# A change to a kernel

A Trainium2 kernel in Tile. Each change is traced through the code before it is run; then its result is given, and at the end why.

## The inputs

From the reference program:

~~~python
D_MODEL = 1024
BATCH = 1
SEQ = 256
DEPTH = 2
GRID_W = 64
CTX_LEN = 256
HEAD_DIM = 64
ROPE_THETA = 10000.0
EPS = 1e-6
N_SUB = 3
N_MOD = 3 * N_SUB
D_FF = 2816
S5_WIDTH = D_MODEL // 2
S5_GROUP = 16
S5_GROUPS = S5_WIDTH // S5_GROUP
S5_STATE = 64
S5_MIN_STEP = 1e-3
S5_MAX_STEP = 1e-1
GA_HEADS = (D_MODEL // 2) // HEAD_DIM
GA_KV = GA_HEADS // 4
AB_IN = S5_WIDTH + (GA_HEADS + 2 * GA_KV) * HEAD_DIM
Q_BLOCK = 128
WIN_HEADS = D_MODEL // HEAD_DIM
WIN_KV = WIN_HEADS // 4
WINDOW = 128
WIN_BLOCK = 128
WIN_IN = (WIN_HEADS + 2 * WIN_KV) * HEAD_DIM
N_EVEN = (DEPTH + 1) // 2
N_ODD = DEPTH // 2
kernel_name = 'hybrid_s5_gqa_swa_macaron_dit'
_drawn_inputs = setup_inputs
def setup_inputs(seed: int = 0) -> dict:
    key = jax.random.key(seed)
    ks = iter(jax.random.split(key, 32))
    f32 = jnp.float32
    def nrm(shape, scale):
        return scale * jax.random.normal(next(ks), shape, f32)
    d = D_MODEL
    g, p, hh = S5_GROUPS, S5_STATE, S5_GROUP
    return {
        'x': nrm((BATCH, SEQ, d), 1.0),
        'c': nrm((BATCH, d), 1.0),
        'ctx': nrm((BATCH, CTX_LEN, d), 1.0),
        'c_ctx': nrm((d,), 1.0),
        'mod_w': nrm((DEPTH, d, N_MOD * d), 0.5 * d ** -0.5),
        'mod_b': nrm((DEPTH, N_MOD * d), 0.01),
        'norm_g': 1.0 + nrm((DEPTH, N_SUB, d), 0.02),
        'ffn_wg': nrm((DEPTH, 2, d, D_FF), d ** -0.5),
        'ffn_wu': nrm((DEPTH, 2, d, D_FF), d ** -0.5),
        'ffn_wd': nrm((DEPTH, 2, D_FF, d), D_FF ** -0.5),
        'w_out': nrm((DEPTH, d, d), d ** -0.5),
        'qk_norm': 1.0 + nrm((DEPTH, 2, HEAD_DIM), 0.02),
        'ab_w_in': nrm((N_EVEN, d, AB_IN), d ** -0.5),
        's5_lam_re': -0.5 + nrm((N_EVEN, 2, g, p), 0.01),
        's5_lam_im': jnp.pi * jnp.arange(p, dtype=f32) + nrm((N_EVEN, 2, g, p), 0.01),
        's5_b_re': nrm((N_EVEN, 2, g, p, hh), (2 * hh) ** -0.5),
        's5_b_im': nrm((N_EVEN, 2, g, p, hh), (2 * hh) ** -0.5),
        's5_c_re': nrm((N_EVEN, 2, g, hh, p), p ** -0.5),
        's5_c_im': nrm((N_EVEN, 2, g, hh, p), p ** -0.5),
        's5_log_step': jax.random.uniform(next(ks), (N_EVEN, 2, g), f32,
                                          math.log(S5_MIN_STEP), math.log(S5_MAX_STEP)),
        's5_d': nrm((N_EVEN, S5_WIDTH), 1.0),
        's5_glu_w': nrm((N_EVEN, 2, S5_WIDTH, S5_WIDTH), S5_WIDTH ** -0.5),
        'win_w_in': nrm((N_ODD, d, WIN_IN), d ** -0.5),
        'win_sink': nrm((N_ODD, WIN_HEADS), 0.5),
    }
def setup_inputs(seed=0):
    import zlib
    import numpy as np
    out = dict(_drawn_inputs(seed))
    spreads = {}
    factors = {'mod_b': 5.682,
     'norm_g': 8.0,
     'qk_norm': 8.0,
     's5_lam_re': 64.0,
     's5_lam_im': 37.736,
     's5_b_re': 51.808,
     's5_b_im': 53.976,
     's5_c_re': 53.112,
     's5_c_im': 55.536,
     's5_log_step': 42.336,
     'win_sink': 8.0}
    for name, (base, spread) in spreads.items():
        noise = np.random.default_rng([zlib.crc32(name.encode()), seed]).standard_normal(out[name].shape)
        drawn = base * np.exp(spread * noise) if base else spread * noise
        out[name] = jnp.asarray(drawn.astype(out[name].dtype))
    for name, factor in factors.items():
        out[name] = (out[name] * factor).astype(out[name].dtype)
    return out
~~~

## The kernel

This version passes the check below. Parts that the changes do not touch are left out, as marked.

~~~python
import math
from contextlib import ExitStack
import numpy as np
import concourse.bass as bass
import concourse.tile as tile
from concourse import mybir
from concourse._compat import with_exitstack
from concourse.masks import make_identity
F32 = mybir.dt.float32
F32R = mybir.dt.float32r
BF16 = mybir.dt.bfloat16
AF = mybir.ActivationFunctionType
# ... lines 13 to 17 left out
KT = D // 128
# ... lines 19 to 22 left out
CTX, LAT = 0, 1
SPAN = [slice(0, 256), slice(256, 512)]
NEG = -1e30
def raw_ap(t, offset, pattern):
    return bass.AP(tensor=t.tensor, offset=t.offset + offset, ap=[list(p) for p in pattern])
@with_exitstack
def hybrid_kernel(ctx: ExitStack, tc: tile.TileContext, x, c, ctx_in, c_ctx, mod_w, mod_b, norm_g, ffn_wg, ffn_wu,
# ... lines 30 to 32 left out
    V, S, G, T = nc.vector, nc.scalar, nc.gpsimd, nc.tensor
    dbg = dbg or {}
    def pool(name, bufs=1, **kw):
        return ctx.enter_context(tc.tile_pool(name=name, bufs=bufs, **kw))
# ... lines 37 to 43 left out
    LOG = (6,)
    LOG = [(("wkv", 1), ("wq", 0, 0), ("wq", 0, 1), ("wq", 1, 0), ("wq", 1, 1), ("wo1", 0), ("wo1", 1))[i] for i in LOG]
    DM = (5,)
    MB = 1
    AE = (1, 1)
    TN = 1
# ... lines 50 to 56 stand in the diff
    TLS = (3, 3)
    SF = (1, 1)
    SO = 1
    MA = 2
    MW = 2
# ... lines 62 to 68 stand in the diff
    WX = 1
    WS = 2
    PG = 1
    ST = (1, 1)
    WK0 = 7
    RM = {(0,2):1,(1,0):1,(2,0):1,(2,2):1,(3,2):1,(4,0):1}
    FL = (1, 3)
    SPL = (1, 1, 1, 1)
    LT = 0
    GT = 3
# ... lines 79 to 85 stand in the diff
    const = pool("const")
# ... lines 87 to 92 stand in the diff
    def ps(name, tag="mm", shape=(128, 512)):
# ... lines 94 to 99 stand in the diff
    V.memset(ones, 1.0)
    mhalf = const.tile([128, 1], F32, name="mhalf")
    V.memset(mhalf, -0.5)
    small = {}
# ... lines 104 to 119 left out
    for s_ in range(2):
# ... lines 121 to 126 left out
    def small_cols():
# ... lines 128 to 130 left out
        S.activation(silc[:, :, 0:2], colsA[:, 0:16].rearrange("p (s k) -> p k s", s=2), AF.Silu)
# ... lines 132 to 137 left out
    class Operand:
        def __init__(self, name):
            self.name, self.t = name, [None, None]
            for half in range(2):
                self.renew(half)
        def renew(self, half, dtype=F32R):
            n = "%s%d" % (self.name, half)
            self.t[half] = hpool.tile([128, 2, 4, 256], dtype, name=n, tag=n)
            return self.t[half]
        def __getitem__(self, ix):
            return self.t[ix[2] // 4][ix[:2] + (ix[2] % 4,) + ix[3:]]
    hh, hl = Operand("hh"), Operand("hl")
    def both(p):
        return p.rearrange("p (a b) -> p a b", a=2)
    def tokens(t):
        return t // 2, slice((t % 2) * 128, (t % 2 + 1) * 128)
    bg = []
    lo_q = []
    def tick(hold=False):
        for _ in range(1):
            if not hold:
                flush()
            for _ in range(lo_rate[0]):
                if lo_q:
                    lo_q.pop(0)[1]()
            for g in list(bg):
                if next(g, "end") == "end":
                    bg.remove(g)
    lo_rate = [2]
# ... lines 167 to 175 left out
            n += 1
        if g in bg:
            bg.remove(g)
    def split(dst_hi, dst_lo, src, eng=None):
# ... lines 180 to 185 stand in the diff
    def fetch():
        while st["fetched"] < len(plan) and st["fetched"] < st["released"] + RB:
            i = st["fetched"]
            kind, key, a, b, srcs = plan[i]
            raw = ring.tile([128, 2048], F32, name="raw", tag="raw", bufs=RB)
            rv = raw[:, 0:a * b].rearrange("p (a b) -> p a b", a=a)
            for dst, src in srcs(rv):
                nc.sync.dma_start(dst, src)
            raws[i] = rv
            st["fetched"] += 1
    def prep(upto):
        while st["prepped"] <= upto and st["prepped"] < st["fetched"]:
            i = st["prepped"]
            kind, key, a, b, srcs = plan[i]
# ... lines 200 to 220 stand in the diff
        while lo_q and lo_q[0][0] <= i:
            lo_q.pop(0)[1]()
    def run_mods(n=None):
        while st["cur"] < len(plan) and plan[st["cur"]][0] == "m" and n != 0:
            n = None if n is None else n - 1
            i = st["cur"]
            fetch()
            mod_chunk(plan[i][1], raws.pop(i))
            st["cur"] += 1
            st["released"] += 1
            fetch()
    def ahead():
        i = st["cur"]
        while i < len(plan) and plan[i][0] != "w":
            i += 1
        prep(i)
    def use_raw(key):
        fetch()
        i = next(i for i in raws if plan[i][1] == key)
        return raws.pop(i)
    def done_raw():
        st["released"] += 1
        fetch()
    def use(key, pre=True, mods=True):
        if mods:
            run_mods()
        while plan[st["cur"]][0] == "s":
            st["cur"] += 1
        i = st["cur"]
        assert plan[i][1] == key, (plan[i][1], key)
        fetch()
        prep(i)
        lo_done(i)
        st["cur"] += 1
        if pre:
            ahead()
        return prepped.pop(i)
    def w_spec(key, w, r0, nr, c0, ncol):
        plan.append(("w", key, nr, ncol, lambda rv: [
# ... lines 260 to 266 left out
    def spread(specs, mods):
# ... lines 268 to 270 left out
        for i, sp in enumerate(specs):
# ... lines 272 to 349 left out
    def mod_gen(l, js, alloc, width):
# ... lines 351 to 353 left out
        raw, ma = {}, {}
# ... lines 355 to 362 left out
        for i, (j, c0, k) in enumerate(items):
            load(i + ahead_)
            for s_ in streams[j]:
                if s_ == streams[j][0] or (k % 2 and width == 1024):
                    yield
                if k == 0:
                    ma[c0, s_] = alloc("ma", c0 * 2 + s_)
                    V.tensor_scalar(ma[c0, s_], raw[i], silc[:, k, s_:s_ + 1], None, op0=OP.mult)
                else:
                    V.scalar_tensor_tensor(ma[c0, s_], raw[i], silc[:, k, s_:s_ + 1], ma[c0, s_], op0=OP.mult, op1=OP.add)
            raw.pop(i)
            if k == KT - 1 and c0 == n - 1:
# ... lines 375 to 377 left out
                for s_ in streams[j]:
                    for g in range(4):
                        c1, o = divmod(g * 256, width)
                        T.matmul(pm[32 * g:32 * g + 32, 0:256], one2[:, s_], ma[c1, s_][:, o:o + 256],
                                 start=s_ == streams[j][0], stop=s_ == LAT, tile_position=(0, 32 * g))
# ... lines 383 to 386 left out
    def sq_part(d, s_):
        late = sq_late.setdefault(s_, [])
        if d == 0:
            acc[s_] = tt("acc%d" % s_, [128, 256], bufs=1)
            S.activation(acc[s_], xT[:, d, SPAN[s_]], AF.Square)
            return
        if len(late) == NLATE[s_]:
            G.tensor_add(acc[s_], acc[s_], late.pop(0))
        sq = tt("sq", [128, 256], tag="half", bufs=3)
        S.activation(sq, xT[:, d, SPAN[s_]], AF.Square)
        late.append(sq)
    def norm_gen(l, s, s_, wait=NW, lag=1):
# ... lines 399 to 402 left out
        for t in range(2):
            for i, a in enumerate(parts):
# ... lines 405 to 408 left out
        G.tensor_tensor(rr, rs, mhalf.to_broadcast([128, 2]), op=OP.pow)
# ... lines 410 to 415 left out
        for i in range(KT + lag):
            if i < KT:
                assert (l, 3 * s, i) in mod_done and (l, 3 * s + 1, i) in mod_done
                h[i] = tt("h", [128, 256], tag="hh2", bufs=3)
                V.scalar_tensor_tensor(h[i], xT[:, i, sl], m[:, l, 3 * s + 1, i, s_:s_ + 1], pn[:, 0:256],
                                       op0=OP.mult, op1=OP.mult)
                if lag == 0:
                    yield
            k = i - lag
            if k >= 0:
                b = m[:, l, 3 * s, k, s_:s_ + 1]
                S.activation(hh[:, s_, k], h[k], AF.Identity, bias=b)
                if k % 2 == 0 or lag == 0:
                    V.scalar_tensor_tensor(hl[:, s_, k], h[k], b, hh[:, s_, k].bitcast(F32), op0=OP.add, op1=OP.subtract)
                else:
                    G.tensor_add(h[k], h[k], b.to_broadcast([128, 256]))
                    G.tensor_sub(hl[:, s_, k], h[k], hh[:, s_, k].bitcast(F32))
                yield k
    class Norm:
        def __init__(self, l, s, streams=(CTX, LAT), wait=NW, lag=1):
            self.k = {s_: -1 for s_ in streams}
            self.g = {s_: self.run(l, s, s_, (wait[0] + (len(streams) == 2 and wait[0] > 0 and s_ == LAT), wait[1]), lag)
                      for s_ in streams}
        def run(self, l, s, s_, wait, lag):
            for k in norm_gen(l, s, s_, wait, lag):
# ... lines 441 to 449 stand in the diff
            while self.k[s_] < k:
                next(self.g[s_])
            if k == KT - 1 and self.g[s_] in bg:
                bg.remove(self.g[s_])
        def need_both(self, k):
            for s_ in (CTX, LAT):
                next(self.g[s_])
            for s_ in (CTX, LAT):
                self.need(s_, k)
    def residual(d, psrc, l, j, s_):
        if (l, j, d) not in mod_done:
            flush()
        assert (l, j, d) in mod_done
        sl = SPAN[s_]
        V.scalar_tensor_tensor(xT[:, d, sl], psrc, m[:, l, j, d, s_:s_ + 1], xT[:, d, sl], op0=OP.mult, op1=OP.add)
    def hidden_post(hid, pg, pu, w):
        sg = tt("sg", [128, 512], tag="full", bufs=3)[:, 0:w]
        S.activation(sg, pg, AF.Silu)
# ... lines 468 to 475 left out
    def ffn(l, i, nm, hid, nxt, whole=False):
        mj = 2 if i == 0 else 8
        halves = (None,) if whole else (CTX, LAT)
        for f0, n in FG:
            hidden = []
            for fp in range(f0 // 2, (f0 + n) // 2):
                pss = [ps("pu") for _ in range(4)]
                fsl = [slice(0, 128), slice(128, 256)]
                if fp == 0:
                    if whole:
                        if not SO:
                            run_mods(1)
                        for e in ST:
                            lo_q.pop(0)[1]((V, G)[e])
                        flush()
                        nm.need_both(0)
                        ahead()
                        nm.need_both(1)
                        lo_done(st["cur"])
# ... lines 495 to 498 left out
                    for k, z in steps if whole else ():
                        for s_ in (CTX, LAT):
                            nm.need(s_, k)
# ... lines 502 to 518 left out
                    for hi_ in () if whole else halves:
                        for zs in ((0, 1), (2, 3)):
                            if cu is None and zs[0] == 2:
                                cu = use(("u", l, i, fp), pre=False)
                            for k in range(KT):
                                nm.need(hi_, k)
                                for z in zs:
                                    w = cg if z < 2 else cu
                                    mm3(pss[z][:, SPAN[hi_]], (w[0][:, k, fsl[z % 2]], w[1][:, k, fsl[z % 2]]),
                                        (hh[:, hi_, k], hl[:, hi_, k]), k == 0, k == KT - 1)
                                if hi_ == CTX and zs[0] == 0 and k in FK:
# ... lines 530 to 532 left out
                            if hi_ == 1 and zs[0] == 0:
                                ahead()
                    if not whole:
                        rests = [hidden_post(hid, pss[z], pss[2 + z], 512) for z in range(2)]
                else:
                    rests = []
                    for half, key in enumerate("gu"):
                        w = use((key, l, i, fp))
                        for f in range(2):
                            z = half * 2 + f
                            for k in range(KT):
                                mm3(both(pss[z]), (w[0][:, k, fsl[f]], w[1][:, k, fsl[f]]), (hh[:, :, k], hl[:, :, k]),
# ... lines 545 to 553 left out
            if f0 < 18:
                for dp in range(4):
                    cd = use(("d", l, i, f0, dp))
                    pds = [ps("pd") for _ in range(2)]
                    def part(e, f):
                        es = slice(e * 128, (e + 1) * 128)
                        mm3(pds[e], (cd[0][:, f, es], cd[1][:, f, es]), hidden[f], f == 0, f == n - 1)
                    for e in range(2):
                        for f in range(n - 1 if dp == 0 else n):
                            part(e, f)
                        if dp and e == 0:
                            for s_ in (CTX, LAT):
# ... lines 566 to 571 left out
                    for e in range(2) if dp == 0 else (1,):
                        for s_ in (CTX, LAT):
                            residual(dp * 2 + e, pds[e][:, SPAN[s_]], l, mj, s_)
                    calm_tick()
            else:
# ... lines 577 to 582 stand in the diff
                def part(s_, d, fs):
                    cd = cds[d // 4]
                    es = slice((d % 4) * 128, (d % 4 + 1) * 128)
                    if (s_, d) not in pds:
                        pds[s_, d] = ps("pd")
                    for f in fs:
                        mm3(pds[s_, d][:, 0:256], (cd[0][:, f, es], cd[1][:, f, es]),
                            (hidden[f][0][:, SPAN[s_]], hidden[f][1][:, SPAN[s_]]), f == 0, f == n - 1)
                for d in range(LD):
                    part(CTX, d, range(n - 1))
                for o, (s_, d) in enumerate(order):
# ... lines 594 to 604 stand in the diff
                return nx
    def ffn_last(l, i, nm, hid, gB, xo):
        NP = DFF // 256
        accs = []
        def down(fp, hd):
# ... lines 610 to 612 left out
            order = [(f, t, slice(hf * 512, hf * 512 + 512)) for f in range(2) for t in range(2) for hf in range(2)]
            if fp == NP - 1:
                order = [(f, t, hs) for t in range(2) for hs in (slice(0, 512), slice(512, 1024)) for f in range(2)]
            for f, t, hs in order:
                tl = slice(t * 128, (t + 1) * 128)
# ... lines 618 to 626 left out
        for fp in range(NP):
# ... lines 628 to 630 left out
            fsl = [slice(0, 128), slice(128, 256)]
            if fp == 0:
                for half, key in enumerate("gu"):
                    w = use((key, l, i, fp))
                    for k in range(KT):
                        nm.need(LAT, k)
                        for f in range(2):
                            mm3(pu[f][:, half], (w[0][:, k, fsl[f]], w[1][:, k, fsl[f]]),
                                (hh[:, LAT, k], hl[:, LAT, k]), k == 0, k == KT - 1)
# ... lines 640 to 645 left out
            else:
                for half, key in enumerate("gu"):
                    w = use((key, l, i, fp))
                    for f in range(2):
                        for k in range(KT):
                            mm3(pu[f][:, half], (w[0][:, k, fsl[f]], w[1][:, k, fsl[f]]),
                                (hh[:, LAT, k], hl[:, LAT, k]), k == 0, k == KT - 1)
# ... lines 653 to 657 left out
            if prev is not None:
# ... lines 659 to 665 left out
    def attn_loads():
        nc.gpsimd.dma_start(gains, raw_ap(qk_norm, 0, [[0, 128], [1, 256]]).rearrange("p (l z d) -> p l z d", l=2, z=2))
        nc.gpsimd.dma_start(sinkb[:, 0], raw_ap(win_sink, 0, [[0, 128], [1, 16]]))
        nc.gpsimd.dma_start(rp, rope.rearrange("(t p) z -> p t z", p=128))
    def rope_tables(l):
        for z in range(2):
            for hf in range(2):
                hs = slice(hf * 32, hf * 32 + 32)
                ho = slice(32 - hf * 32, 64 - hf * 32)
# ... lines 675 to 677 left out
    masks = const.tile([128, 3, 128], BF16, name="masks")
    sinkb = const.tile([128, 2, 16], F32, name="sinkb")
    def win_masks():
# ... lines 681 to 686 left out
        G.tensor_copy(masks[:, 0:2], mf)
        G.tensor_copy(masks[:, 2], ident)
        G.tensor_scalar(sinkb[:, 1], sinkb[:, 0], -1.0, None, op0=OP.mult)
    scr = const.tile([128, 1], F32, name="scr")
    def warm(f):
        S.activation(scr, ones, f)
    def rope_from(psrc, nh, l, z, t, eng=V):
# ... lines 694 to 697 left out
        for h in range(nh):
            S.activation(sq[:, h * 64:(h + 1) * 64], pv[:, h], AF.Square, accum_out=ss[:, h:h + 1])
        y = tt("hy", [128, 512], tag="h", bufs=2)[:, 0:w].rearrange("p (h d) -> p h d", d=64)
        if t is None:
            V.tensor_mul(y, pv, gains[:, l, z, None, :].to_broadcast([128, nh, 64]))
        else:
            t2 = tt("ht2", [128, 512], tag="full", bufs=3)[:, 0:w].rearrange("p (h d) -> p h d", d=64)
            for hf in range(2):
                hs = slice(hf * 32, hf * 32 + 32)
                ho = slice(32 - hf * 32, 64 - hf * 32)
                V.tensor_mul(t2[:, :, hs], pv[:, :, ho], ropeS[:, z, None, t, hs].to_broadcast([128, nh, 32]))
            V.tensor_mul(y, pv, ropeC[:, z, None, t, :].to_broadcast([128, nh, 64]))
            eng.tensor_add(y, y, t2)
        return y, ss[:, 0:nh]
    ready = set()
    def q_gen(ap, psrc, l, t, qT, h0, tok, rq, lag=1, eng=V, wait=1, ce=V):
        y, ss = rope_from(psrc, 8, l, 0, t, eng)
        for _ in range(wait):
            yield
        G.tensor_scalar(ss, ss, 64.0 / HD, 64.0 * EPS, op0=OP.mult, op1=OP.add)
        G.tensor_tensor(rq[:, 0], ss, mhalf.to_broadcast([128, 8]), op=OP.pow)
# ... lines 719 to 725 stand in the diff
            yield
        for i0 in (0, 4):
            pt = ps("pqt", "tp")
            for i in range(4):
                T.transpose(pt[:, i * 128:(i + 1) * 128],
                            hls[i0 // 4][:, i].rearrange("p a d -> p (a d)").bitcast(F32), ident)
            S.copy(qT[:, h0 + i0:h0 + i0 + 4, tok], pt.rearrange("p (h q) -> p h q", h=4))
        ready.add(("q", l, h0, tok.start))
    def k_gen(ap, psrc, nh, l, t, kTh, kTl, tok, lag=(1, 1)):
        y, ss = rope_from(psrc, nh, l, 1, t)
        G.tensor_scalar(ss, ss, 1.0 / HD, EPS, op0=OP.mult, op1=OP.add)
        r = tt("hr", [128, nh])
        G.tensor_tensor(r, ss, mhalf.to_broadcast([128, nh]), op=OP.pow)
        for _ in range(lag[0]):
            yield
# ... lines 741 to 747 stand in the diff
            hls.append(hl)
        for _ in range(lag[1]):
            yield
        for i0 in range(0, nh, 2):
            pt = ps("pkt", "tp")
            for i in range(2):
                for z in range(2):
                    T.transpose(pt[:, (z * 2 + i) * 128:(z * 2 + i + 1) * 128],
                                hls[i0 // 2][:, i, 2 * z:2 * z + 2].rearrange("p a d -> p (a d)").bitcast(F32), ident)
# ... lines 757 to 763 stand in the diff
        def scores(u, kvl):
            qcol, kvp, hg0, nkb, msk = units[u]
            nk = nkb * 128
            kv = kvp * 2 + kvl
            l = 0 if sinkb is None else 1
            assert ("q", l, (kv * 4 + hg0) // 8 * 8, qcol.start) in ready
            assert all(("k", l, b * 128) in ready for b in range(nkb))
            scs = []
            mx = tt("mx", [128, 8], bufs=3)
            for i in range(2):
                h = kv * 4 + hg0 + i
                sc = ps("sc")
                T.matmul(sc[:, 0:nk], qT[:, h, qcol], kTh[:, kv, 0:nk], start=True, stop=False)
                if msk is not None:
                    T.matmul(sc[:, msk[1] * 128:(msk[1] + 1) * 128], mask[:, 2], mask[:, msk[0]], start=False, stop=False)
                T.matmul(sc[:, 0:nk], qT[:, h, qcol], kTl[:, kv, 0:nk], start=False, stop=True)
# ... lines 780 to 782 left out
        def softmax(u, kvl, prev):
            if (u, kvl) in state:
                qcol, kvp, hg0, nkb, msk = units[u]
                nk = nkb * 128
                scs, mx, _ = state[u, kvl]
                hs = slice((kvp * 2 + kvl) * 4 + hg0, (kvp * 2 + kvl) * 4 + hg0 + 2)
                rqu = rq[:, qcol.start // 128]
                V.tensor_mul(mx[:, 2:4], mx[:, 0:2], rqu[:, 1, hs])
                if sinkb is not None:
                    V.tensor_tensor(mx[:, 2:4], mx[:, 2:4], sinkb[:, 1, hs], op=OP.min)
                    G.tensor_add(mx[:, 4:6], mx[:, 2:4], sinkb[:, 0, hs])
# ... lines 794 to 800 stand in the diff
                    P.append(p)
                if sinkb is not None:
                    S.activation(sm[:, 2:4], mx[:, 4:6], AF.Exp)
                state[u, kvl] = [P, sm]
            if prev in state:
                P, sm = state[prev]
                nk = units[prev[0]][3] * 128
                if sinkb is not None:
                    V.tensor_add(sm[:, 0:2], sm[:, 0:2], sm[:, 2:4])
                V.reciprocal(sm[:, 4:6], sm[:, 0:2])
                for i in range(2):
                    if sinkb is None and i == 0:
                        S.activation(P[i][:, 0:nk], P[i][:, 0:nk], AF.Copy, scale=sm[:, 4:5])
                        continue
                    (G if i else V).tensor_scalar(P[i][:, 0:nk], P[i][:, 0:nk], sm[:, 4 + i:5 + i], None, op0=OP.mult)
        def transposes(u, kvl):
            P, sm = state[u, kvl]
            nkb = units[u][3]
            pts = pt_slots[pt_n[0] % len(pt_slots)]
            pt_n[0] += 1
            for i in range(2):
                pt = ps("ppt", "tp")
                for kb in range(nkb):
                    T.transpose(pt[:, kb * 128:(kb + 1) * 128], P[i][:, kb * 128:(kb + 1) * 128], ident)
                S.copy(pts[:, 0:nkb, i * 128:(i + 1) * 128], pt[:, 0:nkb * 128].rearrange("p (b q) -> p b q", b=nkb))
            state[u, kvl] = pts
        def values(u):
            qcol, kvp, hg0, nkb, msk = units[u]
# ... lines 829 to 834 left out
            for i in range(2):
                hi, lo = dst(u, i)
                V.tensor_copy(hi, po[:, i * 128:(i + 1) * 128])
                V.tensor_sub(lo, po[:, i * 128:(i + 1) * 128], hi.bitcast(F32))
        n = len(subs)
        l = 0 if sinkb is None else 1
        TL, dp, sf = TLS[l], DP[l], SF[l]
        for s_ in range(n + TL):
# ... lines 843 to 857 left out
    tab_d = dram.tile([2, 128, 2, 1024], F32, name="tab_d")
    tp_d = dram.tile([240, 512], F32, name="tp_d")
    u_d = dram.tile([512, 512], F32, name="u_d")
    def me_ap(blk, z):
# ... lines 862 to 869 stand in the diff
            t2, e2 = t if t2 is None else t2, e2 or e
            e.tensor_mul(orr, ar, br)
            e.tensor_mul(t, ai, bi)
            e.tensor_sub(orr, orr, t)
# ... lines 874 to 878 left out
        def out_dma(dst, src):
            late.append((dst, src))
# ... lines 881 to 883 left out
        rowsP = pt_("rowsP", [32, 3, 128], tag="ats", bufs=2)
        rowsS = pt_("rowsS", [64, 3, 128], tag="Et0")
        lsP = pt_("lsP", [32, 2])
        lsS = pt_("lsS", [64, 1])
        for i, src in enumerate((lam_re, lam_im)):
            dma(rowsP[:, i, :], src[0].rearrange("r (q a) p -> (r q) (a p)", a=2))
            for z in range(2):
                dma(rowsS[:, i, 64 * z:64 * z + 64], src[0].rearrange("r g p -> (r g) p"))
# ... lines 892 to 910 left out
        lam = pt_("lam", [128, 3, 96], tag="ks1")
# ... lines 912 to 916 left out
        s0 = pt_("s0", [128, 5, 96], tag="CT0")
        s1 = pt_("s1", [128, 5, 96], tag="CT1")
# ... lines 919 to 922 left out
        G.tensor_tensor(er, ee.to_broadcast(W), xr, op=OP.pow)
# ... lines 924 to 951 left out
        S.activation(sh, th, AF.Sin, scale=0.5)
# ... lines 953 to 955 left out
        V.tensor_scalar(cs, sh, 1.0, None, op0=OP.add)
# ... lines 957 to 1000 left out
        for i in range(5):
            if i % 2:
                yield
            nxt = [pt_("us%d%d" % (i, z), U32) for z in range(2)]
# ... lines 1005 to 1046 left out
        st = slice(32, 96)
# ... lines 1048 to 1059 left out
        for r in range(2):
# ... lines 1061 to 1084 left out
            for blk in range(8 + LAG):
# ... lines 1086 to 1108 left out
                if blk >= LAG:
# ... lines 1110 to 1116 left out
                    ats = pt_("ats", [128, 512], bufs=2)
# ... lines 1118 to 1215 left out
    def mixer_ab(nm, ap, nxt):
# ... lines 1217 to 1220 left out
        for s_ in (CTX, LAT):
# ... lines 1222 to 1263 left out
        def s5t(name, bufs=1):
# ... lines 1265 to 1313 left out
                s5["py"][qd] = ps("py", "ms")
# ... lines 1315 to 1339 left out
        def gelu(qp, jh):
# ... lines 1341 to 1348 left out
            hi, lo = (z.t[0][:, jh, 2 * qp:2 * qp + 2] for z in (hh, hl))
# ... lines 1350 to 1373 left out
        for ch, t in enumerate(MX):
            at_tick(t, mod_raw, ch)
        at_tick(AH, ahead)
# ... lines 1377 to 1390 left out
        kTh = ap.tile([128, 2, 512], F32R, name="kTh")
        kTl = ap.tile([128, 2, 512], F32R, name="kTl")
        v = ap.tile([128, 4, 128], F32, name="v")
        qT = ap.tile([128, 8, 512], F32R, name="qT", tag="big")
        ckv = use(("abkv",))
        for t in range(4):
            tk = slice(t * 128, (t + 1) * 128)
            pkv = ps("pkv")
            for k in range(KT):
                s_, tl = tokens(t)
                mm3(pkv[:, 0:256], (hh[:, s_, k, tl], hl[:, s_, k, tl]), (ckv[0][:, k], ckv[1][:, k]), k == 0, k == KT - 1)
            S.copy(v[:, t], pkv[:, 128:256])
            bg.append(k_gen(ap, pkv[:, 0:128], 2, 0, t - 2 if t >= 2 else None, kTh, kTl, tk))
# ... lines 1404 to 1408 left out
        rq = ap.tile([128, 4, 2, 8], F32, name="rq")
        cqs = {}
        for t in range(4):
            s_, tl = tokens(t)
            pq = ps("pq")
            for i in range(2):
# ... lines 1415 to 1417 left out
                for k in range(4):
                    kk = i * 4 + k
                    mm3(pq, (hh[:, s_, kk, tl], hl[:, s_, kk, tl]), (cq[0][:, k], cq[1][:, k]), kk == 0, kk == KT - 1)
                if i:
                    bg.insert(bg.index(sg_), q_gen(ap, pq, 0, t - 2 if t >= 2 else None, qT, 0, slice(t * 128, (t + 1) * 128), rq[:, t], QL[t]))
                tick()
        tick()
# ... lines 1425 to 1431 stand in the diff
        def wo(pd, cw, c0, k, s_, first, last):
            mm3(both(pd) if s_ is None else pd, [w[:, k % 4, c0:c0 + 128] for w in cw],
                [cat(z, slice(None) if s_ is None else s_, k) for z in range(2)], first, last)
        wA = use(("wo0", 1, 0))
# ... lines 1436 to 1442 left out
        for c2 in range(2):
            pz = [ps("pz", "tp" if z < 2 else "ms") for z in range(4)]
            for z in range(2):
                if c2 and z == 1:
                    ahead()
                for k in range(4):
                    if c2 and z and k == 2:
                        lo_done(len(plan))
                    for e in range(2):
                        fs = slice((c2 * 2 + e) * 128, (c2 * 2 + e + 1) * 128)
                        mm3(both(pz[e * 2 + z]), (cw[z][0][:, k, fs], cw[z][1][:, k, fs]), (hh[:, :, k], hl[:, :, k]),
                            k == 0, k == 3)
                tick()
            for e in range(2):
                ct = c2 * 2 + e
                sg = tt("sgm", [128, 512], tag="full", bufs=3)
                S.activation(sg, pz[e * 2 + 1], AF.Sigmoid)
# ... lines 1460 to 1466 left out
        for ks in ((0, 1), (2, 3)):
            for d in range(4):
                for k in ks:
                    wo(pds[d], wB, d * 128, k, None, False, k == 3)
                if ks[0]:
                    for s_ in (CTX, LAT):
                        residual(d, pds[d][:, SPAN[s_]], 0, 5, s_)
                        sq_part(d, s_)
# ... lines 1475 to 1480 stand in the diff
            tick()
        for s_ in (CTX, LAT):
            pl = []
            for d in range(4, KT):
                pl.append(ps("pwo")[:, 0:256])
# ... lines 1486 to 1499 stand in the diff
        w = win_w_in[0]
        for i in range(2):
            w_spec(("wkv", i), w, 512 * i, 4, 1024, 512)
        for hf in range(2):
            for i in range(2):
                w_spec(("wq", hf, i), w, 512 * i, 4, hf * 512, 512)
        for dp in range(4):
            def srcs(rv, cs_=slice(dp * 256, (dp + 1) * 256)):
# ... lines 1508 to 1515 left out
    def mixer_win(nm, ap, nxt):
        kTh = ap.tile([128, 4, 512], F32R, name="kTh1")
        kTl = ap.tile([128, 4, 512], F32R, name="kTl1")
        v = ap.tile([128, 4, 256], F32, name="v1")
        qT = ap.tile([128, 16, 256], F32R, name="qT1")
        rq = ap.tile([128, 2, 2, 16], F32, name="rq1")
        ckv = [use(("wkv", 0), pre=MW == 0 or WA == 0)]
        pk = [ps("pkv1") for _ in range(4)]
        for s_ in (CTX, LAT):
            for kk in range(KT):
                nm.need(s_, kk)
                if kk == 4 and s_ == CTX:
                    ckv.append(use(("wkv", 1), pre=False))
                for t in (0, 1) if s_ == CTX else (2, 3):
                    tl = tokens(t)[1]
                    mm3(pk[t], (hh[:, s_, kk, tl], hl[:, s_, kk, tl]), (ckv[kk // 4][0][:, kk % 4], ckv[kk // 4][1][:, kk % 4]),
                        kk == 0, kk == KT - 1)
                if s_ == CTX and kk in WK:
                    run_mods(1)
                if s_ == CTX and kk == WA:
                    ahead()
                if s_ == LAT and kk == 3:
                    ahead()
                tick()
            for t in (0, 1) if s_ == CTX else (2, 3):
                S.copy(v[:, t], pk[t][:, 256:512])
                bg.append(k_gen(ap, pk[t][:, 0:256], 4, 1, t - 2 if t >= 2 else None, kTh, kTl,
                                slice(t * 128, (t + 1) * 128), KL[s_]))
        for hf in range(2):
            pq = [ps("pq1") for _ in range(2)]
            for i in range(2):
                cq = use(("wq", hf, i))
                for t in range(2):
                    tl = tokens(t)[1]
                    for k in range(4):
                        kk = i * 4 + k
                        mm3(pq[t], (hh[:, LAT, kk, tl], hl[:, LAT, kk, tl]), (cq[0][:, k], cq[1][:, k]), kk == 0, kk == KT - 1)
                    if i == 1:
                        bg.append(q_gen(ap, pq[t], 1, t, qT, hf * 8, slice(t * 128, (t + 1) * 128),
                                        rq[:, t, :, hf * 8:hf * 8 + 8], KL[2 + hf][t],
                                        (V, G)[QE[hf * 2 + t]], SPL[hf * 2 + t],
                                        (V, None)[QC[hf * 2 + t]]))
                    if not (LT and hf and i and t):
                        tick()
        if WX:
            warm(AF.Exp)
        units = [(slice(qt * 128, (qt + 1) * 128), kvp, hg0, 4, (0, 3) if qt == 0 else (1, 2))
# ... lines 1563 to 1569 stand in the diff
            for e in range(2):
                d = dp * 2 + e
                pd = ps("pwo1")
                for k in range(KT):
                    mm3(pd[:, 0:256], (cw[0][:, k, fsl[e]], cw[1][:, k, fsl[e]]), (hh[:, LAT, k], hl[:, LAT, k]), k == 0, k == KT - 1)
                residual(d, pd[:, 0:256], 1, 5, LAT)
                sq_part(d, LAT)
# ... lines 1577 to 1585 left out
        nm = nxt()
        xo_part(0)
        next(nm.g[LAT])
        prep(st["cur"] + 1)
        xo_part(1)
        nm.need(LAT, KT - 1)
# ... lines 1592 to 1605 left out
    for l, i, j in ((0, 1, 8), (1, 0, None)):
        for n, sp in enumerate(ffn_specs(l, i)):
# ... lines 1608 to 1620 left out
    for t in range(4):
        xnat.append(ring.tile([128, 2048], F32, name="xnat", tag="whi" if t < 2 else "wlo", bufs=2))
# ... lines 1623 to 1626 left out
    for s_ in (CTX, LAT):
# ... lines 1628 to 1644 left out
    with tc.tile_pool(name="hid", bufs=1) as hid, tc.tile_pool(name="prep", bufs=1) as pp:
        nm = Norm(0, 0, wait=(0, 1), lag=0)
# ... lines 1647 to 1655 left out
        def nxt():
# ... lines 1657 to 1663 left out
    with tc.tile_pool(name="mix0", bufs=1) as ap:
        nm = mixer_ab(nm, ap, Norm(0, 2))
    dump("x1")
    with tc.tile_pool(name="hid2", bufs=1) as hid:
        def nxt(s_, tables=None):
# ... lines 1669 to 1676 left out
    with tc.tile_pool(name="mix1", bufs=1) as ap:
        nm, pxs = mixer_win(nm, ap, lambda: Norm(1, 2, (LAT,), wait=(0, 1)))
    dump("x4")
    with tc.tile_pool(name="hid3", bufs=1) as hid:
# ... lines 1681 to 1716 left out
    for i, (shape, dtype) in enumerate(_OUTS):
# ... lines 1718 to 1722 left out
~~~

## The check

Each version is built for the chip and then run in the instruction-level simulator with its race detector on. The run must end, and the outputs must be finite and agree with the reference within bounds. A version can fail by a data race, a semaphore race, a deadlock, NaN or inf, wrong values, a read of memory that it has not written, or a refusal by the build. The simulator fills memory that was never written with NaN and refuses most reads of bytes that still belong to an earlier tile. Tile gives a tile its slot at its first write; tiles of one tag take their slots in the order in which the code first writes them, while other ready work may be reordered; a deadlock over slots is found when the kernel is built.

## Change 1, to the kernel above

~~~diff
--- before.py
+++ after.py
@@ -50,7 +50,7 @@
     TG = 0
     ML = 1
     CN = 1
-    NLATE = (1, 2)
+    NLATE = (1, 3)
     WU = 0
     MX = ()
     DP = (0, 0)
@@ -62,7 +62,7 @@
     AB1 = 6
     WA = 2
     IL = 0
-    NW = (1, 1)
+    NW = (0, 2)
     LD = 3
     KC = 0
     QC = (0, 1, 0, 0)
@@ -79,7 +79,6 @@
     GN = 1
     AH = 26
     KL = ((3, 7), (1, 2), (2, 3), (1, 1))
-    PB = (8, 6)
     TBB = 3
     SB = 1
     ctx.enter_context(tc.manual_schedule())
@@ -87,6 +86,7 @@
     resid = pool("resid")
     hpool = pool("hpool")
     ring = pool("ring")
+    xw = pool("xw")
     tmp = pool("tmp")
     psum = pool("psum", space=PSUM)
     dram = pool("dram", space=DRAM)
@@ -94,6 +94,11 @@
         return psum.tile(list(shape), F32, name=name, tag=tag, bufs={"mm": 4, "tp": 2, "ms": 2}[tag])
     def tt(name, shape, tag=None, bufs=2, dtype=F32):
         return tmp.tile(list(shape), dtype, name=name, tag=tag or name, bufs=bufs)
+    xn = [0]
+    def xt_(name, shape, dtype=F32, i=None):
+        if i is None:
+            i = xn[0] = (xn[0] + 1) % 8
+        return xw.tile(list(shape), dtype, name=name, tag="x%d" % i)
     ident = const.tile([128, 128], F32, name="ident")
     make_identity(nc, ident)
     ones = const.tile([128, 1], F32, name="ones")
@@ -180,6 +185,7 @@
         (S.copy if eng is None else eng.tensor_copy)(dst_hi, src)
         V.tensor_sub(dst_lo, src, dst_hi.bitcast(F32))
     RB = 3
+    FIRST = (("abu", 0), ("g", 0, 1, 0), ("g", 1, 0, 0), ("wkv", 0), ("g", 1, 1, 0))
     plan = []
     st = {"cur": 0, "fetched": 0, "released": 0, "prepped": 0}
     raws, prepped = {}, {}
@@ -200,21 +206,35 @@
             if kind != "w":
                 st["prepped"] += 1
                 continue
-            hi = ring.tile([128, 2048], F32R, name="whi", tag="whi", bufs=2)
-            lo = ring.tile([128, 2048], F32R, name="wlo", tag="wlo", bufs=2)
             n = a * b
             raw = raws.pop(i)
-            v = [t[:, 0:n].rearrange("p (a b) -> p a b", a=a) for t in (hi, lo)]
-            np_ = 4 if lo_rate[0] == 1 else 2
-            for j in range(np_):
-                js = slice(j * a // np_, (j + 1) * a // np_)
-                S.copy(v[0][:, js], raw[:, js])
-                lo_q.append((i, lambda eng=G if key in LOG else V, js=js, v=v, raw=raw, a=a: lo_part(js, v, raw, a, eng)))
+            if key in FIRST:
+                assert n == 2048
+                np_ = 4
+                v = [Pieces(z, a, b) for z in ("fhi", "flo")]
+                pieces = list(zip(v[0].t, v[1].t))
+            else:
+                hi = ring.tile([128, 2048], F32R, name="whi", tag="whi", bufs=2)
+                lo = ring.tile([128, 2048], F32R, name="wlo", tag="wlo", bufs=2)
+                v = [t[:, 0:n].rearrange("p (a b) -> p a b", a=a) for t in (hi, lo)]
+                np_ = 4 if lo_rate[0] == 1 else 2
+                pieces = [[t[:, j * a // np_:(j + 1) * a // np_] for t in v] for j in range(np_)]
+            for j, (ph, pl_) in enumerate(pieces):
+                src = raw[:, j * a // np_:(j + 1) * a // np_]
+                S.copy(ph, src)
+                lo_q.append((i, lambda eng=G if key in LOG else V, ph=ph, pl_=pl_, src=src, last=j == np_ - 1:
+                             lo_part(ph, pl_, src, last, eng)))
             prepped[i] = v
             st["prepped"] += 1
-    def lo_part(js, v, raw, a, eng):
-        eng.tensor_sub(v[1][:, js], raw[:, js], v[0][:, js].bitcast(F32))
-        if js.stop == a:
+    class Pieces:
+        def __init__(self, name, a, b):
+            self.n = a // 4
+            self.t = [xt_(name, [128, a // 4, b], F32R, 2 * j + (name == "flo")) for j in range(4)]
+        def __getitem__(self, ix):
+            return self.t[ix[1] // self.n][(ix[0], ix[1] % self.n) + ix[2:]]
+    def lo_part(ph, pl_, src, last, eng):
+        eng.tensor_sub(pl_, src, ph.bitcast(F32))
+        if last:
             st["released"] += 1
             fetch()
     def lo_done(i):
@@ -441,9 +461,6 @@
                 if k is not None:
                     self.k[s_] = k
                 yield
-        def push(self, s_):
-            if 0 <= self.k[s_] < KT - 1:
-                self.need(s_, self.k[s_] + 1)
         def start(self, s_):
             bg.append(self.g[s_])
         def need(self, s_, k):
@@ -577,6 +594,7 @@
                 cds = [use(("d", l, i, f0, dp), pre=dp == 0) for dp in range(2)]
                 nx = nxt()
                 lo_rate[0] = 1
+                ahead()
                 order = [(s_, d) for hf in range(2) for s_ in (CTX, LAT) for d in range(4 * hf, 4 * hf + 4)] if IL else \
                     [(s_, d) for s_ in (CTX, LAT) for d in range(KT)]
                 pds = {}
@@ -594,11 +612,9 @@
                     part(s_, d, (n - 1,) if o < LD else range(n))
                     residual(d, pds.pop((s_, d))[:, 0:256], l, mj, s_)
                     sq_part(d, s_)
-                    if s_ == LAT and d == 3:
-                        ahead()
+                    if s_ == LAT and d == 5:
+                        prep(st["cur"] + 1)
                     tick()
-                    if s_ == LAT:
-                        nx.push(CTX)
                     if d == KT - 1:
                         nx.start(s_)
                 lo_rate[0] = 2
@@ -719,7 +735,7 @@
         G.tensor_scalar(rq[:, 1], rq[:, 0], -1.0, None, op0=OP.mult)
         hls = []
         for i0 in (0, 4):
-            hl = ap.tile([128, 4, 2, 64], F32R, name="qhl", tag="qhl", bufs=2 if l == 0 else 4)
+            hl = ap.tile([128, 4, 2, 64], F32R, name="qhl", tag="qhl", bufs=2) if l == 0 else xt_("qhl", [128, 4, 2, 64], F32R)
             split(hl[:, :, 0], hl[:, :, 1], y[:, i0:i0 + 4], ce)
             hls.append(hl)
         for _ in range(lag):
@@ -741,7 +757,7 @@
         V.tensor_mul(y, y, r[:, :, None].to_broadcast([128, nh, 64]))
         hls = []
         for i0 in range(0, nh, 2):
-            hl = ap.tile([128, 2, 4, 64], F32R, name="khl", tag="P", bufs=PB[l])
+            hl = ap.tile([128, 2, 4, 64], F32R, name="khl", tag="khl", bufs=3) if l else xt_("khl", [128, 2, 4, 64], F32R)
             yy = y[:, i0:i0 + 2, None, :].to_broadcast([128, 2, 2, 64])
             (S.copy if KC & 1 + l else V.tensor_copy)(hl[:, :, 0:2], yy)
             V.tensor_sub(hl[:, :, 2:4], yy, hl[:, :, 0:2].bitcast(F32))
@@ -757,7 +773,7 @@
             S.copy(kTh[:, i0:i0 + 2, tok], pt[:, 0:256].rearrange("p (h q) -> p h q", h=2))
             S.copy(kTl[:, i0:i0 + 2, tok], pt[:, 256:512].rearrange("p (h q) -> p h q", h=2))
         ready.add(("k", l, tok.start))
-    def attention(ap, units, qT, rq, kTh, kTl, v, dst, pt_slots, mask=None, sinkb=None, pbufs=4):
+    def attention(ap, units, qT, rq, kTh, kTl, v, dst, pt_slots, mask=None, sinkb=None):
         subs = [(u, kvl) for u in range(len(units)) for kvl in range(2)]
         state = {}
         pt_n = [0]
@@ -794,7 +810,7 @@
                 sm = tt("smx", [128, 8], bufs=3)
                 P = []
                 for i in range(2):
-                    p = ap.tile([128, 512], F32, name="P", tag="P", bufs=pbufs)
+                    p = xt_("P", [128, 512])
                     S.activation(p[:, 0:nk], scs[i][:, 0:nk], AF.Exp, bias=mx[:, 2 + i:3 + i],
                                  scale=rqu[:, 0, hs.start + i:hs.start + i + 1],
                                  accum_out=sm[:, i:i + 1])
@@ -862,8 +878,16 @@
         return me_d[blk // 2][:, blk % 2].rearrange("p e b z n -> p (e b) z n")[:, :, z, :]
     rho8 = const.tile([128, 32], F32, name="rho8")
     def s5_prep(pp):
+        xi = {"CT0": 0, "CT1": 1, "ks0": 2, "ks1": 3, "Et0": 4, "Et1": 5}
+        na = [0]
         def pt_(name, shape, tag=None, bufs=1):
-            return pp.tile(list(shape), F32, name=name, tag=tag or name, bufs=bufs)
+            tag = tag or name
+            if tag == "ats":
+                na[0] += 1
+                return xt_(name, shape, F32, 6 + na[0] % 2)
+            if tag in xi:
+                return xt_(name, shape, F32, xi[tag])
+            return pp.tile(list(shape), F32, name=name, tag=tag, bufs=bufs)
         E = G
         def cmul(orr, oi, ar, ai, br, bi, t, e=None, t2=None, e2=None):
             e = e or E
@@ -1425,7 +1449,7 @@
         units = [(slice(qt * 128, (qt + 1) * 128), 0, hg0, 4 if qt >= 2 else 2, None) for qt in range(4) for hg0 in (0, 2)]
         attention(ap, units, qT, rq, kTh, kTl, v,
                   lambda u, i: tuple(z[:, u // 4, 4 + units[u][2] + i, tokens(u // 2)[1]] for z in (hh, hl)),
-                  [z[:, s_] for z in (hh.renew(0, F32), hl.renew(0, F32)) for s_ in (CTX, LAT)], pbufs=PB[0])
+                  [z[:, s_] for z in (hh.renew(0, F32), hl.renew(0, F32)) for s_ in (CTX, LAT)])
         gc = ap.tile([128, 2, 2, 4, 256], F32R, name="gc", tag="big")
         def cat(z, s_, k):
             return (hh, hl)[z][:, s_, k] if k >= 4 else gc[:, z, s_, k]
@@ -1475,6 +1499,7 @@
                 tick()
         wA = use(("wo0", 1, 1), pre=False)
         wB = use(("wo0", 0, 1), pre=False)
+        ahead()
         def finish(d, pd, s_):
             residual(d, pd, 0, 5, s_)
             sq_part(d, s_)
@@ -1486,14 +1511,12 @@
                 for k in range(4, 8):
                     wo(pl[-1], wA, (d - 4) * 128, k, s_, k == 4, False)
                 tick()
-            if s_ == LAT:
-                ahead()
             for d in range(4, KT):
                 for k in range(4):
                     wo(pl[d - 4], wB, (d - 4) * 128, k, s_, False, k == 3)
+                if s_ == LAT and d == 5:
+                    prep(st["cur"] + 1)
                 finish(d, pl[d - 4], s_)
-                if s_ == LAT:
-                    nxt.push(CTX)
             nxt.start(s_)
         return nxt
     def win_specs():
@@ -1563,7 +1586,7 @@
                  for kvp in range(2) for qt in range(2) for hg0 in (0, 2)]
         attention(ap, units, qT, rq, kTh, kTl, v,
                   lambda u, i: tuple(z[:, LAT, units[u][1] * 4 + units[u][2] + i, units[u][0]] for z in (hh, hl)),
-                  [ap.tile([128, 4, 256], F32, name="pts%d" % i) for i in range(4)], mask=masks, sinkb=sinkb, pbufs=PB[1])
+                  [ap.tile([128, 4, 256], F32, name="pts%d" % i) for i in range(4)], mask=masks, sinkb=sinkb)
         fsl = [slice(0, 128), slice(128, 256)]
         for dp in range(4):
             cw = use(("wo1", dp))
~~~

### Trace

1. The diff, hunk by hunk.
 - `NLATE` becomes (1, 3) and `NW` becomes (0, 2); `PB` is deleted.
 - Pool `xw` appears with tags `x0`..`x7`; no `bufs` is given, so each tag has one slot. `xt_` rotates `xn` modulo 8 or takes a fixed index.
 - `FIRST` names five weight chunks. In `prep` these become `Pieces`: four hi and four lo tiles of [128, a//4, b].
 - `lo_part` takes slices instead of `js`. `push` is removed, as are its two callers.
 - `ahead()` moves earlier in the last `ffn` group and in `mixer_ab`; `prep(st["cur"] + 1)` is added at d == 5.
 - `qhl`: layer 1 goes to `xt_`. `khl`: layer 0 goes to `xt_`, layer 1 gets its own tag `khl` with `bufs=3`.
 - `P` goes to `xt_`; `pbufs` is dropped. The `s5_prep` tags CT, ks, Et and ats move onto `x` slots.

2. Constants. Does `NLATE` = 3 overrun tag "half" with `bufs=3`? In `sq_part` the pop comes when `len(late) == 3`, before the next `sq` is written. That add on GpSimd reads the oldest tile and precedes the fourth write in code, so `sq`'s three slots suffice unless another user of "half" holds one. Those users are partly in left-out lines. No cycle is printed.

3. `Pieces`. For `wkv`, a=4 and b=512, so n=1 and each piece is [128, 1, 512] F32R, 2 KiB. `ckv[0][0][:, 2]` gives `t[2][(slice, 0)]`, a [128, 512] operand. For "g", a=8 and b=256, so n=2; `w[0][:, 5, fsl]` gives `t[2][:, 1, fsl]`. Indices agree. hi uses x0, x2, x4, x6 and lo uses x1, x3, x5, x7. Each is written whole by `S.copy(ph, src)` or `eng.tensor_sub(pl_, ...)` before a matmul, because `use` calls `lo_done(i)`. The lambda binds `ph`, `pl_`, `src` and `last` as defaults, so the loop variables are not captured late. Legal, and nothing is unwritten.

4. Rotating `P`. Each subunit writes two P tiles, so eight slots hold four subunits, the count `PB[0]` = 8 gave layer 0. Layer 1 goes from 6 to 8. The order of softmax and transposes stands in left-out lines; capacity does not fall there.

5. `khl` in layer 0. nh = 2, so each `k_gen` makes one tile; four generators make four tiles over eight rotating slots. The layer-0 `qhl` stays in `ap`, so no surplus shows.

6. `khl` in layer 1. `k_gen(ap, pk[t][:, 0:256], 4, 1, ...)` has nh = 4, so `for i0 in range(0, nh, 2)` makes two tiles per generator. After the CTX loop, generators t=0 and t=1 are both appended to `bg` with `KL[s_]` = `KL[0]` = (3, 7). How many tiles are alive before the first transpose?

7. Running the ticks by hand. `tick` steps every generator in `bg` once. LAT kk=0: both run `rope_from` and the pow, stopping at the first yield of `lag[0]`. kk=1 and kk=2: second and third yields. kk=3: t=0 writes khl #1 and #2 and stops at the first of seven yields; in the same tick t=1 writes #3 and #4. The transposes reading #1 come only after seven yields: kk=3, 4, 5, 6, 7, then the two wq ticks for i=0. The eighth step, at the tick of i=1, t=0, emits the transposes. So four tiles are alive and `bufs=3` offers three slots. Formerly the tag "P" had `PB[1]` = 6, which held all four.

8. Is the overrun only a delay? The fourth tile gets a slot at its first write, `V.tensor_copy(hl[:, :, 0:2], yy)` (`KC` = 0 selects V). That write must wait until #1 is released, meaning after its TensorE transposes. `tc.manual_schedule()` stands in the kernel, so every later V instruction waits behind it. The question is whether TensorE can reach the transposes of #1 without later V work.

9. Between kk=3 and those transposes TensorE is given LAT matmuls kk=4..7, then wq(0,0) matmuls, then `use(("wq", 0, 1))` and the i=1, t=0 matmuls, and only then the transposes. wq(0,1) is prepared by the `ahead()` inside `use(("wq", 0, 0))`, after kk=3; the `ahead()` at kk=3 reaches only wq(0,0). Its lo halves are `eng.tensor_sub(pl_, ...)` with `eng` = V, because `LOG` holds only index 6, `("wo1", 1)`. They are therefore on V behind the blocked copy. The wq(0,1) matmuls read those lo halves.

10. The cycle: V copy of khl #4 waits for the transposes of khl #1; these follow the wq(0,1) matmuls in TensorE's stream, which `tc.manual_schedule()` also keeps in the order of the code; the matmuls wait for `lo` of wq(0,1); that subtraction sits behind the V copy. Could reordering rescue it? Pulling `lo` ahead of the copy would need V out of FIFO order after emission, or the scheduler to move it; under the manual schedule the printed code gives no such move.

11. Remaining places. `need` still advances the CTX norms without `push`: `nm.need(s_, kk)` runs `next` until k is reached, so hh is written before its reads. In `s5_prep`, `ats` alternates x7 and x6, as two buffers did; liveness against `abu` pieces on x0..x7 depends on left-out lines. Space adds 8 × 2 KiB, with P and prep tags taken out; the total cannot be formed.

12. Weighing. Index, operand and lifetime checks closed elsewhere. The layer-1 `khl` tag holds three tiles where the lockstep generators keep four, and the waiting write stands ahead of V work that the releasing transposes need. The forecast is a slot deadlock, found at the build.

Verdict before the run: it deadlocks (chance of passing: 10 in 100).

### Result

The version deadlocked.

~~~text
DeadlockException: Deadlock detected!
Tile sq_6373 (needed by I-6374, InstActivation from kernel.py::416) is waiting for a slot of tag 'half' of pool 'tmp' (bufs=3); all of that tag's slots are held by sq_6253, sq_6266, sq_6279.
Tile raw_6602 (needed by I-6603, InstDMACopy from kernel.py::199) is waiting for a slot of tag 'raw' (without tag= or offset=, a tile's tag is its name) of pool 'ring' (bufs=3); all of that tag's slots are held by raw_6211, raw_6287, raw_6331.
If the tiles on a line above must be live at the same time, raise bufs= for their tag or give some of them another tag.
  line 1742, in kernel: with tile.TileContext(nc) as tc:
~~~

## Trying a fix

`sq_6373` waits on "half", whose three slots hold `sq_6253`, `sq_6266`, `sq_6279`; the raw line likely follows from that stall. Step 2 counted one stream. In `mixer_ab`, `sq_part` alternates CTX and LAT: after d = 3, LAT keeps d = 1, 2, 3 because of `NLATE = (1, 3)`, and CTX keeps one. At d = 4, CTX's add frees its tile but LAT's third square has taken that slot. The new CTX square needs LAT's oldest add, which stands on GpSimd behind the next CTX add, reader of that very square. Four slots or two late LAT squares would repair it; the latter adds no space and avoids unseen users of "half". The same shortage exists in layer 1's `khl`: steps 6 to 10 count four live tiles against three.

~~~diff
--- before.py
+++ after.py
@@ -51,5 +51,5 @@
     ML = 1
     CN = 1
-    NLATE = (1, 3)
+    NLATE = (1, 2)
     WU = 0
     MX = ()
@@ -758,5 +758,5 @@
         hls = []
         for i0 in range(0, nh, 2):
-            hl = ap.tile([128, 2, 4, 64], F32R, name="khl", tag="khl", bufs=3) if l else xt_("khl", [128, 2, 4, 64], F32R)
+            hl = ap.tile([128, 2, 4, 64], F32R, name="khl", tag="khl", bufs=4) if l else xt_("khl", [128, 2, 4, 64], F32R)
             yy = y[:, i0:i0 + 2, None, :].to_broadcast([128, 2, 2, 64])
             (S.copy if KC & 1 + l else V.tensor_copy)(hl[:, :, 0:2], yy)
~~~

Two LAT squares plus one CTX square fit three slots, and CTX's add frees one before each new write. Four `khl` slots hold the CTX generators' tiles; the LAT generators' tiles can then wait for transposes whose weight halves are subtracted earlier. The extra slot costs 2 KiB per partition, and the space total cannot be formed. Rotating `x` slots shared by weight pieces, `qhl` and `P` may still hide a later deadlock, which keeps the chance moderate. Chance of passing: 70 in 100.

The patched version was refused by the build.

~~~text
ValueError: Not enough space for pool "mix1" with 60.25 kb per partition, max_allocated=0 in MemoryType.SB. There was 60.03125 kb per partition left
  Pool allocated at kernel.py:1700
  line 1743, in kernel: hybrid_kernel(tc, *args)
~~~

### A second try, on top of the first

The first try's `khl` patch fell short on space; the run never reached the deadlock check, so it settles neither slot count. The message is about pool "mix1": `kTh1` and `kTl1` take 8 KiB each, `v1` 4, `qT1` 16, `rq1` 0.25, the four `pts` tiles 16 and four `khl` tiles 8, together 60.25 against 60.03125 left. Three `khl` slots fit, but step 7's four live tiles remain. The `pts` tiles are first written in `attention`, whose assert on `ready` requires every key generator to have emitted its transposes. A repair can supply four `khl` slots without new bytes. The tags `pts0` to `pts3` do: each `pts` tile is 4 KiB and each `khl` 2 KiB. The index (`tok.start // 64 + i0 // 2`) modulo 4 gives the generators 0,1; 2,3; 0,1; 2,3.

~~~diff
--- before.py
+++ after.py
@@ -758,5 +758,5 @@
         hls = []
         for i0 in range(0, nh, 2):
-            hl = ap.tile([128, 2, 4, 64], F32R, name="khl", tag="khl", bufs=4) if l else xt_("khl", [128, 2, 4, 64], F32R)
+            hl = ap.tile([128, 2, 4, 64], F32R, name="khl", tag="pts%d" % ((tok.start // 64 + i0 // 2) % 4), bufs=1) if l else xt_("khl", [128, 2, 4, 64], F32R)
             yy = y[:, i0:i0 + 2, None, :].to_broadcast([128, 2, 2, 64])
             (S.copy if KC & 1 + l else V.tensor_copy)(hl[:, :, 0:2], yy)
~~~

Pool "mix1" falls to 52.25 KiB, under the 60.03125 left. The CTX generators get four separate slots; the LAT ones reuse them after transposes that need no later V work, and `pts` follows them all. Two late LAT squares keep "half" at three. New risks are a tag shared by tiles of different size and dtype, as "P" did before for dtype, and a later deadlock over the `x` slots that no run has yet reached. Chance of passing: 78 in 100.

The patched version passed the check.

The pass confirms that two late LAT squares fit "half" and that mix1 builds with `khl` on the `pts` tags; the patched version was not run on a chip. It cures the stall and gives up the change's longer `NLATE` delay and `khl`'s own tag. The `khl` hunk is not proven to be needed: no run had three `khl` slots beside the restored `NLATE`.

## Why change 1 failed

The rule is in the code: unread squares of both streams count against one tag, together with the square being written. Before the change, LAT kept two and CTX one, so each CTX add left a slot for its next square. The GpSimd order makes the excess a cycle rather than a delay, since `tc.manual_schedule()` keeps that engine's instructions in the order in which the code writes them. For `khl`, `PB[1]` = 6 had held the CTX generators' four tiles.

On a chip. The build stops while the instructions are being ordered, so no program exists and nothing reaches a chip.

The trace in hindsight. The outcome was reached by a wrong cause: steps 6 to 10 blame `khl`, while the message names tag 'half'.

Step 2 is false: "`sq`'s three slots suffice". It counted one stream. Its "No cycle is printed" is false too, since the order of both streams in `mixer_ab` is printed. Step 12's "lifetime checks closed elsewhere" fails with it.

The `khl` overrun holds on recount, but step 7 stops short: generators t=2 and t=3, with `KL[1]` = (1, 2), write four more tiles in the second wq tick, still ahead of the first transposes in the code. Whether three slots would deadlock was not run alone; the patched version gives `khl` four slots under the `pts` tags.

Steps 4 and 11 leaned on left-out lines.

To carry over. When a change lets a stream keep more tiles pending, add up the pending tiles of every stream that shares the tag at the point where they interleave, plus the one being written, and check that the releasing instruction is not queued behind a reader of the waiting tile.
